# Causal masking of the stick-breaking attention weights divided between TensorE and the Pool engine

A Trainium2 kernel in raw Bass, reviewed for correctness before it was run.

## The reference

~~~python
import jax, jax.numpy as jnp
from jax import lax
import numpy as np
D_MODEL = 2048
BATCH = 1
SEQ = 256
DEPTH = 2
MIX_WIDTH = D_MODEL
EPS = 1e-6
LRU_WIDTH = MIX_WIDTH // 2
LRU_BLOCKS = 8
LRU_BLOCK_W = LRU_WIDTH // LRU_BLOCKS
CONV_W = 4
LRU_C = 8.0
MLSTM_WIDTH = MIX_WIDTH // 2
MLSTM_HEADS = 4
MLSTM_DV = MLSTM_WIDTH // MLSTM_HEADS
MLSTM_DK = MLSTM_DV // 2
MLSTM_QK = MLSTM_HEADS * MLSTM_DK
MLSTM_CHUNK = 128
AB_IN = 2 * LRU_WIDTH + 2 * MLSTM_QK + 2 * MLSTM_WIDTH + 2 * MLSTM_HEADS
SB_HEADS = 16
SB_HEAD_DIM = MIX_WIDTH // SB_HEADS
SB_BLOCK = 128
FFN_HIDDEN = ((8 * D_MODEL // 3 + 255) // 256) * 256
kernel_name = "hybrid_rglru_mlstm_stickbreaking_adaln"
def rmsnorm(x, g):
    xf = x.astype(jnp.float32)
    y = xf * lax.rsqrt(jnp.mean(xf * xf, axis=-1, keepdims=True) + EPS)
    return (y * g.astype(jnp.float32)).astype(x.dtype)
def causal_depthwise_conv(x, w, b):
    C = x.shape[-1]
    y = lax.conv_general_dilated(x, w[:, None, :], window_strides=(1,), padding=[(CONV_W - 1, 0)],
                                 dimension_numbers=("NWC", "WIO", "NWC"), feature_group_count=C)
    return y + b
def _linear_recurrence_combine(e1, e2):
    a1, b1 = e1
    a2, b2 = e2
    return a1 * a2, a2 * b1 + b2
def rglru(x, gate_w, gate_b, lam):
    B, S, _ = x.shape
    xb = x.reshape(B, S, LRU_BLOCKS, LRU_BLOCK_W)
    g = jnp.einsum("bsnd,gnde->gbsne", xb, gate_w).reshape(2, B, S, LRU_WIDTH) + gate_b[:, None, None, :]
    r = jax.nn.sigmoid(g[0])
    i = jax.nn.sigmoid(g[1])
    log_a = LRU_C * r * jax.nn.log_sigmoid(lam)
    a = jnp.exp(log_a)
    u = jnp.sqrt(-jnp.expm1(2.0 * log_a)) * (i * x)
    _, h = lax.associative_scan(_linear_recurrence_combine, (a, u), axis=1)
    return h
def mlstm_chunkwise(q, k, v, ig, fg):
    B, S, H, _ = q.shape
    L = MLSTM_CHUNK
    NC = S // L
    def chunks(t):
        t = t.reshape((B, NC, L, H) + t.shape[3:])
        return jnp.moveaxis(jnp.moveaxis(t, 1, 0), 3, 2)
    qc = chunks(q)
    kc = chunks(k * (MLSTM_DK ** -0.5))
    vc = chunks(v)
    lic = chunks(ig)
    lfc = chunks(jax.nn.log_sigmoid(fg))
    causal = jnp.tril(jnp.ones((L, L), dtype=bool))
    def step(carry, xs):
        C, n, m = carry
        qb, kb, vb, li, lf = xs
        bcum = jnp.cumsum(lf, axis=-1)
        Dm = jnp.where(causal, bcum[..., :, None] - bcum[..., None, :] + li[..., None, :], -jnp.inf)
        m_inter = bcum + m[..., None]
        m_t = jnp.maximum(m_inter, jnp.max(Dm, axis=-1))
        w_intra = jnp.exp(Dm - m_t[..., None])
        w_inter = jnp.exp(m_inter - m_t)
        s = jnp.einsum("bhtd,bhsd->bhts", qb, kb) * w_intra
        num = jnp.einsum("bhts,bhsv->bhtv", s, vb) + w_inter[..., None] * jnp.einsum("bhvd,bhtd->bhtv", C, qb)
        den = jnp.sum(s, axis=-1) + w_inter * jnp.einsum("bhd,bhtd->bht", n, qb)
        h = num / jnp.maximum(jnp.abs(den), jnp.exp(-m_t))[..., None]
        b_last = bcum[..., -1]
        gk = b_last[..., None] - bcum + li
        m_new = jnp.maximum(b_last + m, jnp.max(gk, axis=-1))
        decay = jnp.exp(b_last + m - m_new)
        wk = jnp.exp(gk - m_new[..., None])
        C_new = decay[..., None, None] * C + jnp.einsum("bhs,bhsv,bhsd->bhvd", wk, vb, kb)
        n_new = decay[..., None] * n + jnp.einsum("bhs,bhsd->bhd", wk, kb)
        return (C_new, n_new, m_new), h
    init = (jnp.zeros((B, H, MLSTM_DV, MLSTM_DK), jnp.float32),
            jnp.zeros((B, H, MLSTM_DK), jnp.float32),
            jnp.zeros((B, H), jnp.float32))
    _, hs = lax.scan(step, init, (qc, kc, vc, lic, lfc))
    return jnp.transpose(hs, (1, 0, 3, 2, 4)).reshape(B, S, H, MLSTM_DV)
def rglru_mlstm_mixer(h, w_in, w_out, conv_w, conv_b, gate_w, gate_b, lam, m_gate_b, m_norm_g):
    B, S, _ = h.shape
    f32 = jnp.float32
    proj = (h @ w_in).astype(f32)
    cuts = np.cumsum([LRU_WIDTH, LRU_WIDTH, MLSTM_QK, MLSTM_QK, MLSTM_WIDTH, MLSTM_WIDTH, MLSTM_HEADS])
    xa, ya, q, k, v, o, ig, fg = jnp.split(proj, cuts, axis=-1)
    xa = causal_depthwise_conv(xa, conv_w.astype(f32), conv_b.astype(f32))
    out_a = rglru(xa, gate_w.astype(f32), gate_b.astype(f32), lam.astype(f32)) * jax.nn.gelu(ya)
    mgb = m_gate_b.astype(f32)
    hb = mlstm_chunkwise(q.reshape(B, S, MLSTM_HEADS, MLSTM_DK), k.reshape(B, S, MLSTM_HEADS, MLSTM_DK),
                         v.reshape(B, S, MLSTM_HEADS, MLSTM_DV), ig + mgb[0], fg + mgb[1])
    hb = hb * lax.rsqrt(jnp.mean(hb * hb, axis=-1, keepdims=True) + EPS)
    hb = hb * m_norm_g.astype(f32).reshape(MLSTM_HEADS, MLSTM_DV)
    out_b = hb.reshape(B, S, MLSTM_WIDTH) * jax.nn.sigmoid(o)
    mix = jnp.concatenate([out_a, out_b], axis=-1).astype(h.dtype)
    return mix @ w_out
def _stick_breaking_block(qb, kp, vp, start):
    z = jnp.einsum("bhtd,bhsd->bhts", qb, kp) * (SB_HEAD_DIM ** -0.5)
    t_idx = start + jnp.arange(qb.shape[2])
    s_idx = jnp.arange(kp.shape[2])
    mask = s_idx[None, :] < t_idx[:, None]
    log_omb = jnp.where(mask, -jax.nn.softplus(z), 0.0)
    rev = lax.cumsum(log_omb, axis=3, reverse=True)
    log_A = jax.nn.log_sigmoid(z) + (rev - log_omb)
    A = jnp.where(mask, jnp.exp(log_A), 0.0)
    return jnp.einsum("bhts,bhsd->bhtd", A, vp)
def stick_breaking_mixer(h, w_qkv, w_out):
    B, S, _ = h.shape
    qkv = (h @ w_qkv).astype(jnp.float32).reshape(B, S, 3, SB_HEADS, SB_HEAD_DIM)
    qkv = jnp.transpose(qkv, (2, 0, 3, 1, 4))
    q, k, v = qkv[0], qkv[1], qkv[2]
    outs = []
    for start in range(0, S, SB_BLOCK):
        end = start + SB_BLOCK
        outs.append(_stick_breaking_block(q[:, :, start:end], k[:, :, :end], v[:, :, :end], start))
    o = jnp.concatenate(outs, axis=2)
    o = jnp.transpose(o, (0, 2, 1, 3)).reshape(B, S, SB_HEADS * SB_HEAD_DIM).astype(h.dtype)
    return o @ w_out
def swiglu(h, w1, w3, w2):
    return (jax.nn.silu(h @ w1) * (h @ w3)) @ w2
def setup_inputs(seed: int = 0) -> dict:
    key = jax.random.key(seed)
    ks = jax.random.split(key, 24)
    f32 = jnp.float32
    ne, no = (DEPTH + 1) // 2, DEPTH // 2
    def nrm(k, shape, scale):
        return jax.random.normal(k, shape, f32) * scale
    u = jax.random.uniform(ks[13], (ne, LRU_WIDTH), f32, 0.9, 0.999)
    mlstm_gate_b = jnp.stack([nrm(ks[14], (ne, MLSTM_HEADS), 0.1),
                              jax.random.uniform(ks[15], (ne, MLSTM_HEADS), f32, 3.0, 6.0)], axis=1)
    return {
        "x": nrm(ks[0], (BATCH, SEQ, D_MODEL), 1.0),
        "c": nrm(ks[1], (BATCH, D_MODEL), 1.0),
        "ada_w": nrm(ks[2], (DEPTH, 2, D_MODEL, 3 * D_MODEL), 0.5 * D_MODEL ** -0.5),
        "ada_b": nrm(ks[3], (DEPTH, 2, 3 * D_MODEL), 0.02),
        "norm_g": 1.0 + nrm(ks[4], (DEPTH, 2, D_MODEL), 0.02),
        "final_g": 1.0 + nrm(ks[5], (D_MODEL,), 0.02),
        "ffn_w1": nrm(ks[6], (DEPTH, D_MODEL, FFN_HIDDEN), D_MODEL ** -0.5),
        "ffn_w3": nrm(ks[7], (DEPTH, D_MODEL, FFN_HIDDEN), D_MODEL ** -0.5),
        "ffn_w2": nrm(ks[8], (DEPTH, FFN_HIDDEN, D_MODEL), FFN_HIDDEN ** -0.5),
        "ab_w_in": nrm(ks[9], (ne, D_MODEL, AB_IN), D_MODEL ** -0.5),
        "ab_w_out": nrm(ks[10], (ne, MIX_WIDTH, D_MODEL), MIX_WIDTH ** -0.5),
        "lru_conv_w": nrm(ks[11], (ne, CONV_W, LRU_WIDTH), CONV_W ** -0.5),
        "lru_conv_b": nrm(ks[12], (ne, LRU_WIDTH), 0.02),
        "lru_gate_w": nrm(ks[16], (ne, 2, LRU_BLOCKS, LRU_BLOCK_W, LRU_BLOCK_W), LRU_BLOCK_W ** -0.5),
        "lru_gate_b": nrm(ks[17], (ne, 2, LRU_WIDTH), 0.02),
        "lru_lambda": jnp.log(u) - jnp.log1p(-u),
        "mlstm_gate_b": mlstm_gate_b,
        "mlstm_norm_g": 1.0 + nrm(ks[18], (ne, MLSTM_WIDTH), 0.02),
        "sb_w_qkv": nrm(ks[19], (no, D_MODEL, 3 * SB_HEADS * SB_HEAD_DIM), D_MODEL ** -0.5),
        "sb_w_out": nrm(ks[20], (no, SB_HEADS * SB_HEAD_DIM, D_MODEL), (SB_HEADS * SB_HEAD_DIM) ** -0.5),
    }
def reference(x, c, ada_w, ada_b, norm_g, final_g, ffn_w1, ffn_w3, ffn_w2,
              ab_w_in, ab_w_out, lru_conv_w, lru_conv_b, lru_gate_w, lru_gate_b, lru_lambda,
              mlstm_gate_b, mlstm_norm_g, sb_w_qkv, sb_w_out):
    c_act = jax.nn.silu(c)
    for layer in range(DEPTH):
        j = layer // 2
        shift, scale, gate = jnp.split(c_act @ ada_w[layer, 0] + ada_b[layer, 0], 3, axis=-1)
        hn = rmsnorm(x, norm_g[layer, 0]) * (1.0 + scale[:, None, :]) + shift[:, None, :]
        if layer % 2 == 0:
            y = rglru_mlstm_mixer(hn, ab_w_in[j], ab_w_out[j], lru_conv_w[j], lru_conv_b[j],
                                  lru_gate_w[j], lru_gate_b[j], lru_lambda[j],
                                  mlstm_gate_b[j], mlstm_norm_g[j])
        else:
            y = stick_breaking_mixer(hn, sb_w_qkv[j], sb_w_out[j])
        x = x + gate[:, None, :] * y
        shift, scale, gate = jnp.split(c_act @ ada_w[layer, 1] + ada_b[layer, 1], 3, axis=-1)
        hn = rmsnorm(x, norm_g[layer, 1]) * (1.0 + scale[:, None, :]) + shift[:, None, :]
        x = x + gate[:, None, :] * swiglu(hn, ffn_w1[layer], ffn_w3[layer], ffn_w2[layer])
    return rmsnorm(x, final_g)
_drawn_inputs = setup_inputs
def setup_inputs(seed=0):
    import zlib
    import numpy as np
    out = dict(_drawn_inputs(seed))
    spreads = {}
    factors = {'norm_g': 4.498,
     'final_g': 7.544,
     'lru_conv_b': 8.0,
     'lru_gate_b': 8.0,
     'mlstm_norm_g': 27.36}
    for name, (base, spread) in spreads.items():
        noise = np.random.default_rng([zlib.crc32(name.encode()), seed]).standard_normal(out[name].shape)
        drawn = base * np.exp(spread * noise) if base else spread * noise
        out[name] = __import__('jax').numpy.asarray(drawn.astype(out[name].dtype))
    for name, factor in factors.items():
        out[name] = (out[name] * factor).astype(out[name].dtype)
    return out
~~~

## The kernel before

This version passed the check below.

Parts that the change does not touch are left out, as marked.

~~~python
from contextlib import ExitStack
import concourse.bass as bass
from concourse import mybir
ALU = mybir.AluOpType
ACT = mybir.ActivationFunctionType
AX = mybir.AxisListType
F32 = mybir.dt.float32
F32R = mybir.dt.float32r
P = 128
T = 256
D = 2048
KT = D // P
FFN = 5632
FT = FFN // P
EPS = 1e-6
HM = 4
DK = 128
DV = 256
DH = 128
LT = 8
LRU_C = 8.0
GROUPS = [16, 16, 12]
CH = 4
HALF = D // 2
HK = KT // 2
NEVER = -1e30
CREDIT = 4
EARLY = 2 * KT
UP = [2 * n // CH for n in GROUPS]
DOWN = KT // CH
FFN_BODIES = sum(UP) + DOWN * len(GROUPS)
# ... lines 32 to 37 left out
BODIES = FFN1 + FFN_BODIES
LAST_UPDATE = [None, OUT0, FFN0 + FFN_BODIES - DOWN, OUT1, BODIES - DOWN]
NORM_OF = {"up0": 1, "q": 2, "up1": 3}
NORM_BEHIND = {"out0": 1, "down0short": 2, "out1": 3}
TOKEN_TILES = [(range(0, 3), range(3, 6)), (range(6, 9), range(9, 12)), (range(12, 13), ()), (range(13, 15), ())]
VARIANCE_AT, SPREAD_AT = 6, 10
OUT_PARTS = [(0, 4), (4, 4), (8, 4), (12, 2), (14, 2)]
UPDATES = {"out0": 0, "down0": KT, "out1": KT * 4, "down1": KT * 5}
STORED = {"q": (0, 0, 0, 8, float(DH) ** -0.5), "k": (4, 0, 4, 8, 1.0)}
FULL = ("o", "x_branch", "y_branch")
FULL_UNITS = (2, 2, 2, 2, 2, 3, 1, 2, 1, 2, 2, 2, 1, 1, 1, 1, 1, 2, 2, 2, 2, 2, 2, 2)
FULL_PE = {0: [("gate_sums", None)], 1: [("gate_rows", None)], 3: [("head", 0)], 5: [("head", 1)], 7: [("head", 2)], 9: [("head", 3)],
           11: [("head", 4)], 12: [("lru", 0)], 13: [("head_roots", None)], 14: [("lru", 1)],
           16: [("lru", 2)], 18: [("lru", 3)]}
FULL_ACT_FIRST = {3: [("rows_spread", None)], 11: [("head", 4)], 13: [("lru_roots", 0)], 15: [("rstd_rows", None), ("lru_roots", 1)], 17: [("lru_roots", 2)], 18: [("lru_out", 0)],
                  19: [("lru_roots", 3), ("lru_out", 1)], 20: [("lru_out", 2), ("lru_out", 3)], 21: [("lru_out", 4)],
                  22: [("lru_out", 5)], 23: [("lru_out", 6)]}
FULL_ACT = {1: [("gate_rows", None)], 2: [("rows_out", None)], 3: [("head", 0)], 5: [("head", 1)], 7: [("head", 2)], 9: [("head", 3)], 12: [("lru", 0)],
            13: [("head_roots", None)], 14: [("lru", 1)], 15: [("rstd_spread", None)], 16: [("mlstm_low", None), ("lru", 2)], 18: [("lru", 3)],
            23: [("lru_out", 7)]}
FULL_DVE = {0: [("mixer_inputs", None)], 1: [("gate_sums", None)], 2: [("gate_rows", None)], 3: [("mixer_constants", None)], 4: [("head", 0)], 6: [("head", 1)], 8: [("head", 2)],
# ... lines 59 to 64 left out
FULL_RING = 6
FULL_RINGED = 36
FULL_LOADS = 9
# ... lines 68 to 124 left out
def split_lead(n, s):
    return n + (s + 2) // CH, (s + 2) % CH
def units_at(s, units):
    return range(s * units // CH, (s + 1) * units // CH)
def bank(kind, s):
    return (s + 2) % CH if kind == "k" else s
def full_units(slot):
    first = EARLY + sum(FULL_UNITS[:slot])
    return range(first, first + FULL_UNITS[slot])
def splits_ahead(n, s, kind, units, raw_start):
    if kind in FULL:
        return split_lead(n, s)[0] == OUT0
    if raw_start:
        return s >= 2
    return units >= 0 or s < 2
def split_next(n, s, raw_start_next):
    if raw_start_next and s >= 2:
        return n + 1, s, True
    return (*split_lead(n, s), False)
def second_width(kind, s, i):
    if "short" in kind and (s < 2 or not isinstance(i, int) or i < DOWN - 1):
        return (GROUPS[2] - HK) * P
    return HALF
def place_of(s, raw_start):
    return (s + 2) % CH if raw_start else s
def starts_raw(kind, fresh):
    return fresh and kind in NORM_OF
def raw_start_next(units, last):
    return last and units >= 0
def bass_trunk(nc, xT, c_row, wts, ada, ada_b, norm_g, wgate, conv, lru_w, lru_b, lam, gate_b, mnorm_g, rows, out):
    with ExitStack() as ctx:
        def sb(name, shape, dt=F32):
            return ctx.enter_context(nc.sbuf_tensor(name, shape, dt))
        def sem(name):
            return ctx.enter_context(nc.semaphore(name))
        ps = ctx.enter_context(nc.psum_tensor("ps", [P, 8, 512], F32))
        x = sb("x", [P, KT, T])
        with nc.sbuf_tensor("hn_full", [P, KT, T], F32) as hn_full, nc.sbuf_tensor("lru_space", [P, KT, T], F32) as lru_space:
            pass
        hn = sb("hn", [P, KT, 2, T], F32R)
        with nc.sbuf_tensor("mid_space", [P, KT, 2, T], F32) as mid_space:
            pass
        mid = sb("mid", [P, KT, 2, T], F32R)
        raw = sb("raw", [P, CH, D])
        with nc.sbuf_tensor("adaw_more", [P, FULL_RING - 2, D], F32) as adaw_more:
            pass
        whigh = sb("whigh", [P, 4, HALF], F32R)
        wlow = sb("wlow", [P, 4, HALF], F32R)
        adaw = sb("adaw", [P, 2, D])
        cact = sb("cact", [P, D])
        with nc.sbuf_tensor("work_r", [P, 34, T], F32R) as work_r:
            pass
        work = sb("work", [P, 34, T])
        mod = sb("mod", [P, 12 * KT])
        dots = sb("dots", [P, 8])
# ... lines 180 to 185 left out
        with nc.sbuf_tensor("minus", [P, P], F32) as minus:
            pass
        minus_r = sb("minus_r", [P, P], F32R)
        with nc.sbuf_tensor("ident", [P, P], F32) as ident, nc.sbuf_tensor("shut", [P, P], F32) as shut:
            pass
        ident_r = sb("ident_r", [P, P], F32R)
        shut_r = sb("shut_r", [P, P], F32R)
        with nc.sbuf_tensor("tri", [P, P], F32) as tri:
            pass
        tri_r = sb("tri_r", [P, P], F32R)
        pick = sb("pick", [P, HM, HM])
        epsb = sb("epsb", [P, 1])
        convw = sb("convw", [P, LT, 5])
        lrub = sb("lrub", [P, 2, LT])
        lamb = sb("lamb", [P, LT])
        lamt = sb("lamt", [P, 4, LT])
        lruc = sb("lruc", [P, 2, LT])
        mng = sb("mng", [P, 8])
        gb = sb("gb", [HM, 2])
        gcol = sb("gcol", [P, 2, HM])
        weight_loaded = [sem(f"weight_loaded{s}") for s in range(CH)]
        ada_loaded = [sem(f"ada_loaded{s}") for s in range(2)]
        more_loaded = [sem(f"more_loaded{s}") for s in range(FULL_RING - 2)]
        names = """c_loaded c_spread norm_consts_loaded small_loaded lru_w_loaded stored
            extra_loaded x_squared squares_added start_scaled start_ready start_done qk_summed v_summed v_stored
            high_ready low_ready halves_multiplied chunks_evicted half_added half_stored
            unit_done mod_added c_ready consts_ready pick_ready
            square_step last_squared squares_total variance_ready std_ready rstd_ready rstd_spread slope_ready scaled_ready
            hn_high_ready hn_ready final_ready
            silu_ready hidden_product hidden_high hidden_ready
            lam_abs lam_exp lam_ready
            tokens_ready gained_ready rstd_stored raw_columns raw_scaled
            masks_ready gates_summed gate_halves gate_rows forget_abs forget_exp forget_log
            decay_rows rows_written rows_spread rstd_written gate_cols gate_cols_read m_scores_raw m_weights m_masked m_scored m_products m_floor_ready m_den_abs m_normed
            m_squared m_square_summed m_meansq m_roots m_rstd_rows m_rstd_spread m_gated m_out m_high
            conv_tap conv_ready lru_gates_ready lru_tanh lru_decay lru_a_ready lru_in_gated lru_root_in
            lru_roots lru_in lru_state lru_out lru_high mixer_low
                        s_scores s_abs s_exp1 s_log s_softplus s_masked s_soft_high s_soft_low s_logits s_probs
            s_out s_high s_low dve_chain pool_chain""".split()
        S = {n: sem(n) for n in names}
        x_loaded = [sem(f"x_loaded{q}") for q in range(4)]
        O, X, Y = (work[:, i:i + 8, :] for i in (8, 16, 24))
        GW, XC = lru_space[:, 0:8, :], lru_space[:, 8:16, :]
        def flat(ap):
            return ap.rearrange("p a t -> p (a t)")
        def work_tile(i):
            return flat(work[:, bass.ds(i, 1), :])
        vtok = [flat(work[:, 16 + 4 * j:20 + 4 * j, :]) for j in range(2)]
        m_weight = flat(work[:, 24:27, :])[:, 0:T + P]
        m_score = flat(work[:, 24:27, :])[:, T + P:2 * (T + P)]
        m_floor = work[:, 27, :]
        m_square = work[:, 28:30, :]
        def m_square_sum(h):
            return head2_squares[:, :] if h == 2 else work[:, 30 + h, :]
        def lru_gates(n):
            return ps[:, 6 + n % 2, 0:T], ps[:, 6 + n % 2, T:2 * T]
        s_vtok = flat(work[:, 12:16, :]).rearrange("p (j n) -> p j n", j=2)
        def s_soft(w):
            return flat(work[:, 16 + 3 * w:19 + 3 * w, :]).rearrange("p (h n) -> p h n", h=2)
        def s_parts(w):
            return tuple(work_r[:, i + 3 * w:i + 3 * w + 3, :].rearrange("p a t -> p (a t)").rearrange("p (h n) -> p h n", h=2) for i in (28, 16))
        def s_tmp(w):
            return flat(work[:, 22 + 3 * w:25 + 3 * w, :]).rearrange("p (h n) -> p h n", h=2)
        def row(i):
            return work[0:HM, 24 + i if i < 6 else 26 + i, :]
# ... lines 251 to 262 left out
        def normed(j):
            return work[:, 8:12, :] if j % 2 == 0 else work[:, 29:33, :]
        ident_f = ident_r[:, :].bitcast(F32)
        def masked_blocks(b):
            return ps[:, b, :].rearrange("p (a t) -> p a t", a=2)[:, :, 0:P]
        def mask():
            return shut_r[:, :].rearrange("p (a t) -> p a t", a=1).to_broadcast([P, 2, P])
        wg = work[:, 30, 0:8 * KT].rearrange("p (k g) -> p k g", g=8)
        extra = flat(work[:, 16:24, :])
        start_squares = work[:, 0:KT, :]
        rstd_full = work[:, 31, :]
        def mod_vec(i, m=slice(0, KT)):
            return mod[:, i * KT:i * KT + KT][:, m]
        def units_count(v):
# ... lines 277 to 292 left out
        EARLY_LOADS = EARLY // 4
        START_LOADS = KT // 3
        ADA_LOADS = EARLY_LOADS + FULL_LOADS - (EARLY + sum(FULL_UNITS)) // 2
        def weight_count(n, s):
            return (n + (EARLY_LOADS if s >= 2 else START_LOADS)) * 16 + 16
        block = ctx.enter_context(nc.Block())
        @block.sync
        def _(sp):
            sp.dma_start(cact[0:1, :], c_row).then_inc(S["c_loaded"], 16)
# ... lines 302 to 311 left out
            def full_body(n):
                for s in range(CH):
                    sp.wait_ge(S["halves_multiplied"], n * 8 + 2 * s + 2 + CREDIT)
                    sp.dma_start(raw[:, s, :], wts[n * CH + s + CH + KT, :, :]).then_inc(weight_loaded[s], 16)
                    for u in full_units(n * CH + s):
                        ahead = u + FULL_RING
                        if ahead < EARLY + FULL_RINGED + 2:
                            load_unit(ahead)
                        elif u >= EARLY + FULL_RINGED and u + 2 < EARLY + sum(FULL_UNITS):
                            load_unit(u + 2)
            def body(n, kind, q, i, pair, units, fresh=False, inner={}, last=False):
                if kind in FULL:
                    return full_body(n)
                for s in range(CH):
                    if units >= 0:
                        held = place_of(s, starts_raw(kind, fresh))
                        if starts_raw(kind, fresh) and held < 2:
                            sp.wait_ge(S["halves_multiplied"], n * 8 + 2 * held + 2 + CREDIT)
                        else:
# ... lines 331 to 338 left out
            def between(name, c):
                if name == "prologue":
# ... lines 341 to 358 left out
                    for u in range(EARLY, EARLY + FULL_RING):
                        load_unit(u)
                if name == "norm" and c == 4:
                    for j, (first, tiles) in enumerate(OUT_PARTS):
                        part = slice(first, first + tiles)
                        sp.wait_ge(S["final_ready"], j + 1)
                        sp.dma_start(out[:, part, :], x[:, part, :]).then_inc(S["stored"], 16)
                    sp.wait_ge(S["stored"], 16 * len(OUT_PARTS))
            run_stream(sp, body, between)
        @block.gpsimd
        def _(pool):
            pool.memset(ones[:, :], 1.0).then_inc(S["pool_chain"], 1)
            pool.memset(minus[:, :], -1.0).then_inc(S["pool_chain"], 1)
            pool.memset(epsb[:, :], EPS).then_inc(S["consts_ready"], 1)
            pool.memset(shut[:, :], NEVER).then_inc(S["pool_chain"], 1)
            pool.memset(pick[:, :, :], 0.0).then_inc(S["pool_chain"], 1)
            pool.wait_ge(S["pool_chain"], 4)
            for h in range(HM):
                pool.memset(pick[:, h, h:h + 1], 1.0).then_inc(S["pick_ready"], 1)
            pool.affine_select(out=ident[:, :], in_=ones[:, :], compare_op=ALU.is_equal, fill=0.0, base=0,
                               pattern=[[-1, P]], channel_multiplier=1).then_inc(S["consts_ready"], 1)
            pool.affine_select(out=tri[:, :], in_=minus[:, :], compare_op=ALU.is_ge, fill=0.0, base=0,
                               pattern=[[-1, P]], channel_multiplier=1).then_inc(S["consts_ready"], 1)
            pool.affine_select(out=shut[:, :], in_=shut[:, :], compare_op=ALU.is_ge, fill=0.0, base=0,
                               pattern=[[-1, P]], channel_multiplier=1).then_inc(S["consts_ready"], 1)
            def squares(norm):
                done = 31 * (norm - 1)
                pool.wait_ge(S["variance_ready"], norm)
                pool.wait_ge(S["chunks_evicted"], LAST_UPDATE[norm] * CH + 1 + CREDIT)
                pool.memset(squares_sum, 0.0).then_inc(S["square_step"], 1)
                def squared(m):
                    xm = x[:, bass.ds(m, 1), :].rearrange("p a t -> p (a t)")
                    pool.wait_ge(S["chunks_evicted"], m + LAST_UPDATE[norm] * CH + 1 + CREDIT)
                    pool.wait_ge(S["square_step"], m * 2 + done + 1)
                    pool.tensor_tensor(square, xm, xm, ALU.mult).then_inc(S["square_step"], 1)
                with pool.Fori(0, KT - 1) as m:
                    squared(m)
                    pool.wait_ge(S["square_step"], m * 2 + done + 2)
                    pool.tensor_tensor(squares_sum, squares_sum, square, ALU.add).then_inc(S["square_step"], 1)
            def between(name, c):
                if name == "norm":
                    squares(c)
                elif name == "head":
                    pool.wait_ge(S["m_weights"], c + 1)
                    for block in (slice(0, P), slice(T, T + P)):
                        m = m_weight[:, block]
                        pool.affine_select(out=m, in_=m, compare_op=ALU.is_ge, fill=0.0, base=0,
                                           pattern=[[1, P]], channel_multiplier=-1).then_inc(S["m_masked"], 1)
                elif name == "scores":
                    for w in range(2):
                        pool.wait_ge(S["s_softplus"], c * 2 + w + 1)
                        for h in range(2):
                            for block in (slice(0, P), slice(T, T + P)):
                                m = s_soft(w)[:, h, block]
                                pool.affine_select(out=m, in_=m, compare_op=ALU.is_gt, fill=0.0, base=0,
                                                   pattern=[[1, P]], channel_multiplier=-1).then_inc(S["s_masked"], 1)
            for h in range(HM):
                between("head", h)
            between("norm", 1)
            between("norm", 2)
            for g in range(4):
                between("scores", g)
            between("norm", 3)
            between("norm", 4)
        @block.scalar
        def _(act):
            def split(n, s, skips, h, width=HALF):
                place = place_of(s, skips)
                if h == 0:
                    act.wait_ge(weight_loaded[place], weight_count(n, place))
                if isinstance(n, int) and n == OUT0 and s < 2:
                    act.wait_ge(S["unit_done"], EARLY + FULL_RINGED + 2)
                else:
                    act.wait_ge(S["halves_multiplied"], n * 8 + 2 * s + h + 1 - 4 * skips)
                act.activation(whigh[:, (2 * s + h) % 4, 0:width], raw[:, place, h * HALF:h * HALF + width], ACT.Copy)\
                   .then_inc(S["high_ready"], 5 if skips and s == 2 and h == 0 else 1)
            def gained_tile(m):
                act.wait_ge(S["chunks_evicted"], LAST_UPDATE[4] * CH + m + 1 + CREDIT)
                act.activation(gained[:, m, :], x[:, m, :], ACT.Copy, scale=gains[:, 4, m:m + 1]).then_inc(S["gained_ready"], 1)
            def tokens_tile(norm, m):
                if m >= 12:
                    act.wait_ge(S["chunks_evicted"], LAST_UPDATE[norm] * CH + m + 1 + CREDIT)
                act.activation(tokens[:, m, 0:T], x[:, m, :], ACT.Copy, scale=slope[:, m:m + 1]).then_inc(S["tokens_ready"], 1)
            def full_body(n, kind, i):
                for s in range(CH):
                    m, slot = 4 * i + s, n * CH + s
                    chunk = ps[:, s, 0:T]
                    if splits_ahead(n, s, kind, 0, False):
                        for h in range(2):
                            split(*split_lead(n, s), False, h)
                    for stage in FULL_ACT_FIRST.get(slot, ()):
                        between(*stage)
# ... lines 451 to 459 left out
                    for stage in FULL_ACT.get(slot, ()):
                        between(*stage)
            def body(n, kind, q, i, pair, units, fresh=False, inner={}, last=False):
                if kind in FULL:
                    return full_body(n, kind, i)
                for s in range(CH):
                    if last and s == CH - 1:
                        act.activation(warm[:, :], epsb[:, :], ACT.Sqrt)
                    ahead = splits_ahead(n, s, kind, units, starts_raw(kind, fresh))
# ... lines 469 to 471 left out
                    if raw_start_next(units, last):
# ... lines 473 to 477 left out
                        for m in TOKEN_TILES[s][0]:
                            tokens_tile(norm, m)
                    if kind in STORED and not (starts_raw(kind, fresh) and s < 2):
                        first, tiles, number, numbers, factor = STORED[kind]
                        act.wait_ge(S["halves_multiplied"], n * 8 + 2 * s + 2 + CREDIT)
                        dst = work_tile(i * tiles + (first + s))
                        act.activation(dst, ps[:, bank(kind, s), T:2 * T], ACT.Copy, scale=factor)\
                           .then_inc(S["half_stored"], 1)
                    if kind[:2] == "up" and s % 2:
                        act.wait_ge(S["chunks_evicted"], n * CH + s + CREDIT)
                        if starts_raw(kind, fresh) and s == 1:
                            act.activation(work[:, 2, :], work[:, 0, :], ACT.Silu, bias=raw_col[:, 0:1]).then_inc(S["silu_ready"], 1)
                        else:
# ... lines 491 to 493 left out
                    if raw_start_next(units, last):
                        for m in TOKEN_TILES[s][1]:
                            tokens_tile(norm, m)
                    if kind == "down1short" and last:
                        for part in TOKEN_TILES[s]:
                            for m in part:
                                gained_tile(m)
                    for stage in inner.get(s, ()):
# ... lines 502 to 515 left out
            def between(name, c):
# ... lines 517 to 520 left out
                elif name == "prologue":
                    for q in range(4):
                        part = slice(4 * q, 4 * q + 4)
                        act.wait_ge(x_loaded[q], 16)
                        act.activation(start_squares[:, part, :], x[:, part, :], ACT.Square).then_inc(S["x_squared"], 1)
                    for b in range(4):
                        act.wait_ge(S["c_spread"], b + 1)
# ... lines 528 to 530 left out
                    act.activation(tri_r[:, :], tri[:, :], ACT.Copy).then_inc(S["masks_ready"], 1)
                    act.activation(minus_r[:, :], minus[:, :], ACT.Copy).then_inc(S["masks_ready"], 1)
                    act.activation(ident_r[:, :], ident[:, :], ACT.Copy).then_inc(S["masks_ready"], 1)
                    act.activation(shut_r[:, :], shut[:, :], ACT.Copy).then_inc(S["masks_ready"], 1)
                    act.wait_ge(S["variance_ready"], 1)
# ... lines 536 to 620 left out
                elif name == "scores":
                    for w in range(2):
                        act.wait_ge(S["s_scores"], c * 2 + w + 1)
                        act.activation(s_tmp(w), ps[:, 4 + 2 * w:6 + 2 * w, 0:T + P], ACT.Abs).then_inc(S["s_abs"], 1)
                    for w in range(2):
                        act.wait_ge(S["s_abs"], c * 2 + w + 1)
                        act.activation(s_tmp(w), s_tmp(w), ACT.Exp, scale=-1.0).then_inc(S["s_exp1"], 1)
                    for w in range(2):
                        act.wait_ge(S["s_exp1"], c * 2 + w + 1)
                        act.activation(s_tmp(w), s_tmp(w), ACT.Ln, bias=ones[:, 0:1]).then_inc(S["s_log"], 1)
                elif name == "soft_parts":
                    for w in range(2):
                        act.wait_ge(S["s_masked"], (c * 2 + w) * 4 + 4)
                        act.activation(s_parts(w)[0], s_soft(w), ACT.Copy).then_inc(S["s_soft_high"], 1)
                elif name in ("sums", "last_sums"):
                    for w in range(2):
                        act.wait_ge(S["s_logits"], c * 2 + w + 1)
                        act.activation(s_tmp(w), ps[:, 4 + 2 * w:6 + 2 * w, 0:T + P], ACT.Exp).then_inc(S["s_probs"], 1)
                elif name in ("values", "last_values"):
                    for w in range(2):
# ... lines 641 to 645 left out
        def _(dve):
# ... lines 647 to 651 left out
            def split(n, s, skips, h, width=HALF):
                dve.wait_ge(S["high_ready"], n * 8 + 2 * s + h + 1)
                half = (2 * s + h) % 4
                dve.tensor_tensor(wlow[:, half, 0:width], raw[:, place_of(s, skips), h * HALF:h * HALF + width],
                                  whigh[:, half, 0:width].bitcast(F32), ALU.subtract)\
                   .then_inc(S["low_ready"], 5 if skips and s == 2 and h == 0 else 1)
            def add_unit(place, u, first):
                if u == 0 and first is not None:
# ... lines 660 to 685 left out
            def full_body(n, kind):
# ... lines 687 to 702 left out
                if n == IN0 + 5:
                    between(*FULL_DVE[24][0])
            def body(n, kind, q, i, pair, units, fresh=False, inner={}, last=False):
                if kind in FULL:
                    return full_body(n, kind)
# ... lines 708 to 841 left out
            def between(name, c):
# ... lines 843 to 985 left out
                elif name == "scores":
                    for w in range(2):
                        z = ps[:, 4 + 2 * w:6 + 2 * w, 0:T + P]
                        dve.wait_ge(S["s_log"], c * 2 + w + 1)
                        dve.scalar_tensor_tensor(s_soft(w), z, 0.0, s_tmp(w), ALU.max, ALU.add).then_inc(S["s_softplus"], 1)
                elif name == "soft_parts":
                    for w in range(2):
                        high, low = s_parts(w)
                        dve.wait_ge(S["s_soft_high"], c * 2 + w + 1)
                        dve.tensor_tensor(low, s_soft(w), high.bitcast(F32), ALU.subtract).then_inc(S["s_soft_low"], 1)
                elif name in ("values", "last_values"):
                    for w in range(2):
# ... lines 998 to 1003 left out
        def _(pe):
# ... lines 1005 to 1072 left out
            def start_tile(k):
# ... lines 1074 to 1087 left out
                if k < KT - 1:
                    ins.then_inc(S["start_done"], 1)
            def body(n, kind, q, i, pair, units, fresh=False, inner={}, last=False):
                if kind == "vs":
                    return tokens_body(n, kind, inner)
# ... lines 1093 to 1100 left out
                for s in range(2 if fresh else 0, CH):
                    pe.wait_ge(S["chunks_evicted"], n * CH + (min(s + 3, CH) if kind == "k" else s + 1))
                    for h in range(2):
                        pe.wait_ge(S["low_ready"], n * 8 + 2 * s + h + 1)
                        half = (2 * s + h) % 4
                        awaits_tokens = starts_raw(kind, fresh) and s == 2
                        for k in range(min(HK, kts - h * HK)):
                            kk = h * HK + k
# ... lines 1109 to 1120 left out
                            if k % 2 == 0:
                                pe.matmul(ps[:, bank(kind, s), T:2 * T], wlow[:, half, w], src[:, kk, 0, :], start=False, stop=False,
                                          skip_group_check=True)
                        ins.then_inc(S["halves_multiplied"], 1)
                    for stage in inner.get(s, ()):
# ... lines 1126 to 1129 left out
            def column_sums(squares, first, final):
                for j in range(2):
                    ins = pe.matmul(ps[:, 7, j:j + 1], squares[:, j * P:j * P + P], ones[:, 0:1], start=first and j == 0,
                                    stop=final, skip_group_check=True)
                return ins
            def variance(c):
# ... lines 1136 to 1139 left out
                pe.wait_ge(S["square_step"], 31 * c)
                column_sums(squares_sum, True, False)
                pe.wait_ge(S["last_squared"], c)
                column_sums(last_square, False, True).then_inc(S["variance_ready"], 1)
            def spread(c):
                pe.wait_ge(S["rstd_ready"], c + 1)
                for j in range(2):
                    ins = pe.matmul(rstd_row[:, j * P:j * P + P], rstd[:, j:j + 1].to_broadcast([P, P]), ident_f,
                                    start=True, stop=True, skip_group_check=True)
                ins.then_inc(S["rstd_spread"], 1)
            def between(name, c):
                if name == "start":
                    pe.sem_inc(S["halves_multiplied"], CREDIT)
                elif name == "prologue":
# ... lines 1154 to 1159 left out
                    keep_busy(10)
                    for i, m in enumerate((12, 13, 0, 1)):
                        pe.wait_ge(S["squares_added"], 3 + i // 2)
                        ins = pe.matmul(ps[:, 7, 0:T], ones[:, :], start_squares[:, m, :], start=i == 0, stop=i == 3)
                    ins.then_inc(S["variance_ready"], 1)
                    keep_busy(14)
                    for k in range(KT):
                        start_tile(k)
                elif name == "norm" and c == 4:
                    keep_busy(3)
                    variance(c)
# ... lines 1171 to 1185 left out
                elif name == "head":
                    def causal(dst, lhs):
                        pe.matmul(dst, lhs[0], m_score[:, 0:T], start=True, stop=False, skip_group_check=True)
                        return pe.matmul(dst[:, P:T], lhs[1], m_score[:, T:T + P], start=False, stop=True, skip_group_check=True)
                    if c == 0:
                        pe.wait_ge(S["decay_rows"], 1)
# ... lines 1192 to 1212 left out
                elif name == "head_roots":
                    pe.wait_ge(S["pick_ready"], HM)
                    pe.wait_ge(S["m_square_summed"], 3)
                    for h in range(3):
                        pe.matmul(ps[0:HM, 4, 0:T], pick[:, h, :], m_square_sum(h), start=h == 0, stop=False, skip_group_check=True)
                    pe.wait_ge(S["m_squared"], 4)
                    for v in range(2):
                        ins = pe.matmul(ps[0:HM, 4, 0:T], pick[:, 3, :], m_square[:, v, :], start=False, stop=v == 1,
                                        skip_group_check=True)
                    ins.then_inc(S["m_meansq"], 1)
                elif name == "lru":
                    pe.wait_ge(S["lru_w_loaded"], 16)
                    gw = flat(GW).rearrange("p (g n e) -> p g n e", g=2, n=LT)
                    if c:
                        pe.wait_ge(S["lru_in"], 2 * c)
                    else:
                        pe.wait_ge(S["m_normed"], HM)
                    for n in (2 * c, 2 * c + 1):
                        pe.wait_ge(S["conv_ready"], n + 1)
                        for g, gate in enumerate(lru_gates(n)):
                            ins = pe.matmul(gate, gw[:, g, n, :], XC[:, n, :], start=True, stop=True)
                        ins.then_inc(S["lru_gates_ready"], 1)
                elif name == "scores":
                    pe.wait_ge(S["chunks_evicted"], (c * 3 + (IN1 + 2)) * CH + CREDIT)
                    pe.wait_ge(S["s_low"], c * 2 + 2)
                    for w in range(2):
                        for h in (2 * w, 2 * w + 1):
                            q, k = work[:, h, :], work[:, 4 + h, :]
                            pe.matmul(ps[:, 4 + h, 0:T], k[:, 0:P], q, start=True, stop=False, skip_group_check=True)
                            ins = pe.matmul(ps[:, 4 + h, T:T + P], k[:, P:T], q[:, P:T], start=False, stop=False,
                                            skip_group_check=True)
                        ins.then_inc(S["s_scores"], 1)
                elif name == "sums":
                    for w in range(2):
                        pe.wait_ge(S["s_soft_low"], c * 2 + w + 1)
                        for h in range(2):
                            z = ps[:, 4 + 2 * w + h, :]
                            for part in s_parts(w):
                                pe.matmul(z[:, 0:T + P], tri_r[:, :], part[:, h, :], start=False, stop=False, skip_group_check=True)
                            for part in s_parts(w):
                                pe.matmul(z[:, P:T], minus_r[:, :], part[:, h, T:T + P], start=False, stop=False, skip_group_check=True)
                            ins = pe.matmul(masked_blocks(4 + 2 * w + h), ident_r[:, :], mask(), start=False, stop=True,
                                            skip_group_check=True)
                        ins.then_inc(S["s_logits"], 1)
                elif name == "values":
                    pe.wait_ge(S["chunks_evicted"], (c * 3 + (IN1 + 3)) * CH + CREDIT)
                    for w in range(2):
                        pe.wait_ge(S["s_probs"], c * 2 + w + 1)
                        for h in range(2):
                            dst = ps[:, 4 + 2 * w, h * T:h * T + T]
                            probs = s_tmp(w)[:, h, :]
                            col = (2 * w + h) * P
                            pe.matmul(dst, s_vtok[:, 0, col:col + P], probs[:, 0:T], start=True, stop=False, skip_group_check=True)
                            ins = pe.matmul(dst[:, P:T], s_vtok[:, 1, col:col + P], probs[:, T:T + P], start=False, stop=True,
                                            skip_group_check=True)
                        ins.then_inc(S["s_out"], 1)
            run_stream(pe, body, between)
def kernel(x, c, ada_w, ada_b, norm_g, final_g, ffn_w1, ffn_w3, ffn_w2, ab_w_in, ab_w_out, lru_conv_w, lru_conv_b,
           lru_gate_w, lru_gate_b, lru_lambda, mlstm_gate_b, mlstm_norm_g, sb_w_qkv, sb_w_out):
    import numpy as np
    import concourse.bacc as bacc
    from concourse.bass_utils import run_bass_kernel_spmd as run
    def chunks(w):
        k, n = w.shape
        return w.reshape(k // P, P, n // P, P).transpose(2, 1, 0, 3).reshape(n // P, P, k)
    x, ada_w, w_in = np.asarray(x), np.asarray(ada_w), np.asarray(ab_w_in)[0]
    w1, w3, w2 = (np.asarray(w) for w in (ffn_w1, ffn_w3, ffn_w2))
    wts = np.zeros((KT + BODIES * CH, P, D), w_in.dtype)
    at = [0]
    def put(c):
        wts[at[0]:at[0] + c.shape[0], :, :c.shape[2]] = c
        at[0] += c.shape[0]
    def put_ffn(layer):
        first = 0
        for n in GROUPS:
            cols = slice(first * P, (first + n) * P)
            put(np.stack([chunks(w1[layer][:, cols]), chunks(w3[layer][:, cols])], axis=1).reshape(2 * n, P, D))
            put(chunks(w2[layer][cols]))
# ... lines 1291 to 1301 left out
    for g in range(4):
        for j, layout in enumerate((chunks, chunks, token_chunks)):
            put(layout(qkv[:, j * D + g * 512:j * D + g * 512 + 512]))
    put(chunks(np.asarray(sb_w_out)[0]))
# ... lines 1306 to 1325 left out
    data = {name: np.ascontiguousarray(a) for name, a in data.items()}
    nc = bacc.Bacc("TRN2", target_bir_lowering=False, num_devices=1)
    args = {name: nc.dram_tensor(name + "_dram", a.shape, mybir.dt.from_np(a.dtype), kind="ExternalInput").ap()
            for name, a in data.items()}
    rows = [nc.dram_tensor(name, (HM, width), F32, kind="Internal").ap() for name, width in (("decay_dram", 2 * T), ("roots_dram", T))]
    out = nc.dram_tensor("out_dram", (P, KT, T), F32, kind="ExternalOutput").ap()
# ... lines 1332 to 1335 left out
~~~

## The change

The stick-breaking layer used to close masked positions by adding `NEVER` to the logits, with one more `ident_r` × `mask()` matmul per head before the exponential. For the groups that run inside the hardware loop, the change drops that matmul. Pool instead zeroes the two diagonal blocks of the exponentiated weights with `affine_select`, and signals a new semaphore, `s_probs_masked`, that the value matmuls wait for. The last group, whose index is a Python integer, keeps the mask on TensorE. The aim is to move work from the busy TensorE to an idle Pool.

~~~diff
--- before.py
+++ after.py
@@ -148,8 +148,10 @@
 def place_of(s, raw_start):
     return (s + 2) % CH if raw_start else s
 def starts_raw(kind, fresh):
     return fresh and kind in NORM_OF
+def pool_masks(c):
+    return not isinstance(c, int)
 def raw_start_next(units, last):
     return last and units >= 0
 def bass_trunk(nc, xT, c_row, wts, ada, ada_b, norm_g, wgate, conv, lru_w, lru_b, lam, gate_b, mnorm_g, rows, out):
     with ExitStack() as ctx:
@@ -219,9 +221,9 @@
             decay_rows rows_written rows_spread rstd_written gate_cols gate_cols_read m_scores_raw m_weights m_masked m_scored m_products m_floor_ready m_den_abs m_normed
             m_squared m_square_summed m_meansq m_roots m_rstd_rows m_rstd_spread m_gated m_out m_high
             conv_tap conv_ready lru_gates_ready lru_tanh lru_decay lru_a_ready lru_in_gated lru_root_in
             lru_roots lru_in lru_state lru_out lru_high mixer_low
-                        s_scores s_abs s_exp1 s_log s_softplus s_masked s_soft_high s_soft_low s_logits s_probs
+                        s_scores s_abs s_exp1 s_log s_softplus s_masked s_soft_high s_soft_low s_logits s_probs s_probs_masked
             s_out s_high s_low dve_chain pool_chain""".split()
         S = {n: sem(n) for n in names}
         x_loaded = [sem(f"x_loaded{q}") for q in range(4)]
         O, X, Y = (work[:, i:i + 8, :] for i in (8, 16, 24))
@@ -403,8 +405,16 @@
                     for block in (slice(0, P), slice(T, T + P)):
                         m = m_weight[:, block]
                         pool.affine_select(out=m, in_=m, compare_op=ALU.is_ge, fill=0.0, base=0,
                                            pattern=[[1, P]], channel_multiplier=-1).then_inc(S["m_masked"], 1)
+                elif name == "probs":
+                    for w in range(2):
+                        pool.wait_ge(S["s_probs"], c * 2 + w + 1)
+                        for h in range(2):
+                            for block in (slice(0, P), slice(T, T + P)):
+                                m = s_tmp(w)[:, h, block]
+                                pool.affine_select(out=m, in_=m, compare_op=ALU.is_gt, fill=0.0, base=0,
+                                                   pattern=[[1, P]], channel_multiplier=-1).then_inc(S["s_probs_masked"], 1)
                 elif name == "scores":
                     for w in range(2):
                         pool.wait_ge(S["s_softplus"], c * 2 + w + 1)
                         for h in range(2):
@@ -417,8 +427,10 @@
             between("norm", 1)
             between("norm", 2)
             for g in range(4):
                 between("scores", g)
+                if g < 3:
+                    between("probs", g)
             between("norm", 3)
             between("norm", 4)
         @block.scalar
         def _(act):
@@ -1248,17 +1260,22 @@
                         for h in range(2):
                             z = ps[:, 4 + 2 * w + h, :]
                             for part in s_parts(w):
                                 pe.matmul(z[:, 0:T + P], tri_r[:, :], part[:, h, :], start=False, stop=False, skip_group_check=True)
-                            for part in s_parts(w):
-                                pe.matmul(z[:, P:T], minus_r[:, :], part[:, h, T:T + P], start=False, stop=False, skip_group_check=True)
-                            ins = pe.matmul(masked_blocks(4 + 2 * w + h), ident_r[:, :], mask(), start=False, stop=True,
-                                            skip_group_check=True)
+                            for i, part in enumerate(s_parts(w)):
+                                ins = pe.matmul(z[:, P:T], minus_r[:, :], part[:, h, T:T + P], start=False, stop=i == 1 and pool_masks(c),
+                                                skip_group_check=True)
+                            if not pool_masks(c):
+                                ins = pe.matmul(masked_blocks(4 + 2 * w + h), ident_r[:, :], mask(), start=False, stop=True,
+                                                skip_group_check=True)
                         ins.then_inc(S["s_logits"], 1)
                 elif name == "values":
                     pe.wait_ge(S["chunks_evicted"], (c * 3 + (IN1 + 3)) * CH + CREDIT)
                     for w in range(2):
-                        pe.wait_ge(S["s_probs"], c * 2 + w + 1)
+                        if pool_masks(c):
+                            pe.wait_ge(S["s_probs_masked"], (c * 2 + w) * 4 + 4)
+                        else:
+                            pe.wait_ge(S["s_probs"], c * 2 + w + 1)
                         for h in range(2):
                             dst = ps[:, 4 + 2 * w, h * T:h * T + T]
                             probs = s_tmp(w)[:, h, :]
                             col = (2 * w + h) * P
~~~

## The check

The check is the build for the chip, then a run in the instruction-level simulator with its race detector on. The run must end, and the outputs must be finite and agree with the reference within bounds. The ways it can end:

A. it passes
B. a data race: two accesses to the same memory (SBUF, PSUM or DRAM) that nothing orders, a PSUM bank conflict among them
C. a semaphore race: a wait that different increments can meet, or an increment or clear that is not ordered with a wait and can change what the wait sees
D. deadlock or hang: instructions wait on each other for ever, whether the build finds the cycle, the simulator stops, or the run times out
E. NaN or inf turns up in an output or on the way
F. wrong values: finite, but they differ from the reference by more than the check allows
G. a read of memory that was never written or still holds another tile's data, or an access out of bounds
H. the build refuses the kernel: no space, an operand or instruction that the hardware rules do not allow, or a check of the builder such as low-precision accumulation
I. the chip stops the program with an error

## The review, before the run

**Order on `s_tmp`.** ACT writes the weights and increments `s_probs`. Pool waits with `pool.wait_ge(S["s_probs"], c * 2 + w + 1)` and rewrites blocks 0:128 and 256:384 in place. PE waits on `s_probs_masked` before it reads. The middle block 128:256 comes straight from ACT, but Pool's wait carries that order to PE, as `s_masked` already does for `s_soft`. The next ACT write (`Abs`) waits on `s_scores`, which PE signals after these value matmuls. Safe.

**Counts.** Each w gives 2 heads × 2 blocks = 4 increments, 8 per group. The wait `(c * 2 + w) * 4 + 4` gives 4, 8, 12, 16, 20, 24 over groups 0 to 2. Pool runs `probs` for g = 0, 1, 2, which also ends at 24. One engine increments in order, so there is no ambiguous wait.

**Deadlock.** Pool runs scores(g), then probs(g). Scores(g+1) on PE reuse banks 4–7, so they follow values(g). Pool waits on nothing that needs its own later work.

**Which groups.** `pool_masks(c)` needs c to be a loop register for exactly groups 0–2, in both `sums` and `values`. The stream code is left out. A fresh q body followed by a three-trip loop, with the last group outside, fits `g < 3`. If `sums` of one group saw a loop register and `values` a Python integer, a mask would be lost or raced.

**PSUM.** The dropped matmul was the last accumulation on each bank. `ins` is now the second `minus_r` matmul, so `s_logits` still follows all PE writes of both heads. The `stop` flag moves to columns P:T; all these matmuls carry `skip_group_check=True`. Columns P:T were already read without a stop of their own. Safe.

**Mask geometry.** Pattern `[[1, P]]` with multiplier −1 and `is_gt` keeps t > s, in the same two blocks as `masked_blocks`. Columns P:T need no mask. Correct.

**Numerics: the place of least trust.** `tri` holds −1 where p ≥ column, so the logit is z minus the sum of masked softplus over s' ≥ s. At a masked position s ≥ t, every term of that sum has been zeroed by the `scores` stage on Pool. The logit there is the raw score z, with no softplus to bound it. The old code added −1e30 before `ACT.Exp`; the new code computes exp(z) first.

The reference input sets the size of z. `norm_g` is scaled by 4.498. The adaLN scale has a spread near 0.3, so hn has an rms of about 4.498 × √1.09 ≈ 4.7. The q and k weights have variance 1/D, so q and k entries also have a spread near 4.7. With `float(DH) ** -0.5`, z has a standard deviation of about 22.

fp32 exp overflows above 88.7, about 4.0 standard deviations, with one-sided probability near 3e-5. Groups 0–2 hold 12 heads × 2 blocks × 128·129/2 ≈ 198,000 masked positions. About six overflows are expected, and a run with none is very unlikely. ScalarE computes in fp32 (the Trainium skill, "ScalarE: Activation LUTs"), so this line writes inf:

`act.activation(s_tmp(w), ps[:, 4 + 2 * w:6 + 2 * w, 0:T + P], ACT.Exp)`

Pool's `affine_select` replaces these entries with 0.0 before PE reads them, so the output itself would probably be finite and right. A simulator that rejects non-finite values in ACT's result or Pool's input stops there first. Unmasked positions are safe: their logit contains −softplus(z), so it is at most about zero. The earlier `Exp` takes −|z| and is safe too.

The change would pass only if non-finite intermediates are tolerated.

Chances: A 0.22, B 0.05, C 0.01, D 0.04, E 0.59, F 0.06, G 0.01, H 0.01, I 0.01.

Forecast: E

## The result

The version produced NaN or inf.

~~~text
NonfiniteError: dt.float32@ps_set+2048:[[4096, 128], [512, 2], [1, 384]]_acted has 3 nonfinite elements, 0.0030517578125%
~~~

## Why

**The fault.** For groups whose index is not a Python integer, the change skips

`ins = pe.matmul(masked_blocks(4 + 2 * w + h), ident_r[:, :], mask(), start=False, stop=True,`

That matmul added `NEVER`, −1e30, to every masked logit before the exponential. In its place, Pool zeroes the masked entries after the exponential. ACT therefore evaluates exp on masked logits that nothing bounds.

**Why the masked logit is large.** `tri` keeps −1 where the partition index is at least the column index. After the `tri_r` matmuls, position (s, t) in a diagonal block holds z minus the sum of stored softplus over s' ≥ s. Pool's `scores` stage has already zeroed that softplus wherever s' ≥ t. At a masked position s ≥ t, so every term of the sum is zero and the logit is the bare score z. At an unmasked position the sum includes softplus(z) itself, and the logit stays at about zero or below.

**Why it overflows.** With `norm_g` multiplied by 4.498, the normalised input has an rms near 4.7, and z has a standard deviation near 22. In fp32, exp overflows above about 88.7, roughly four standard deviations. One Exp instruction covers two heads with two diagonal blocks of 8,256 masked entries each, 33,024 in all. About one overflow per instruction is expected, so three in one instruction is plausible.

**How the message fits.** The pattern `[[4096, 128], [512, 2], [1, 384]]` is 128 partitions, two banks and 384 columns, or 98,304 elements. Three of these are 0.0030517578125%. Read in elements, as the strides are, offset 2048 is bank 4. That is `ps[:, 4 + 2 * w:6 + 2 * w, 0:T + P]` with w = 0. The `Abs` activation reads the same region, but it cannot turn finite scores into non-finite values. The instruction is therefore this one:

`act.activation(s_tmp(w), ps[:, 4 + 2 * w:6 + 2 * w, 0:T + P], ACT.Exp).then_inc(S["s_probs"], 1)`

The simulator objects to the result of ACT itself, before Pool could replace the entries.

**Repair.** No repair is shown. The one that the evidence supports is to restore the `ident_r` × `mask()` matmul for every group, and to remove the `probs` stage and the wait on `s_probs_masked`. That gives back the printed earlier version, which passed. It cures the cause, since exp(−1e30) is 0. Making `pool_masks` return false by itself would not be enough: PE would wait only for `s_probs` while Pool still rewrote `s_tmp`.

To keep the mask on Pool, the logits would have to be bounded before Exp, for example clamped to at most 0. That clamp hardly alters the unmasked entries, but costs another pass over PSUM (not run).

The `s_probs_masked` counts, the moved `stop` flag and the affine patterns have no part in this failure.

**Not settled.** The message does not say which group failed, which three positions, or whether the values were inf or NaN. Inf at masked positions follows from the arithmetic. Whether the final output would have been right is not run.

## On a chip

Probably only the checker objects, provided that Pool's `affine_select` truly replaces masked entries with 0.0: PE waits for `s_probs_masked` and would never read the overflowed values. This rests on the code. Nothing shown states what the chip's exp returns for such a large finite input, or how Pool carries out the select.

## The review in hindsight

The review was right, in letter and in cause. The deciding step was to work out what the `tri_r` sum leaves at a masked position: "every term of that sum has been zeroed by the `scores` stage on Pool", so the logit is the raw z. The second step was to size z from the factor 4.498 on `norm_g` and count the masked positions, which turned a possible overflow into an expected one.

Its estimate of about six overflows over six instructions is compatible with three in one. It left open whether the simulator tolerates a non-finite value that is later overwritten, and the run settled that for a result of ACT: the simulator does not. It named no instruction number and no single group among groups 0–2, and the message does not supply a group either.

## What to carry to other kernels

When a mask moves from before an exponential to after it, work out what the exponential now receives at the masked positions. The bound that protects valid entries may not hold there, as here where the softplus that bounds the logit had itself been masked to zero. Size those inputs from the actual input scales and compare them with 88.7 for fp32. In this run the simulator rejected a non-finite result of ACT although a later instruction was to overwrite the masked entries.
